# A change to a kernel

A Trainium2 kernel in Tile for eight cores. Each change is traced through the code before it is run; then its result is given, and at the end why.

## The inputs

From the reference program:

~~~python
D_MODEL = 1024
BATCH = 1
SEQ = 256
DEPTH = 1
GRID_W = 64
CTX_LEN = 256
D_MIX = D_MODEL
N_MIXERS = 4
W_GROUP = D_MIX // N_MIXERS
N_SUB = 4
D_SUB = W_GROUP // N_SUB
OFF_A_X = 0
OFF_A_G = W_GROUP
OFF_B = 2 * W_GROUP
OFF_C = 3 * W_GROUP
OFF_D = 4 * W_GROUP
D_IN = 6 * W_GROUP
RG_CONV = 4
RG_C = 8.0
POOL_WINDOWS = (2, 4, 8, 16)
CONF_KERNEL = 31
N_EXPERTS = 32
TOP_K = 4
D_FF = D_MODEL
SWIGLU_LIMIT = 7.0
SWIGLU_ALPHA = 1.702
MOE_BLOCK = 256
EPS = 1e-6
kernel_name = "hybrid_rglru_pool_fourier_conformer_moe_dit"
_first_inputs = setup_float32
_narrow_inputs = setup_float32
~~~

The reference program's inputs, by name, type and shape, before any split over the cores:

~~~text
x: bfloat16 [1, 256, 1024]
c: bfloat16 [1, 1024]
ctx: bfloat16 [1, 256, 1024]
c_ctx: bfloat16 [1024]
w_mod: bfloat16 [1, 1024, 6144]
b_mod: bfloat16 [1, 6144]
norm1_g: bfloat16 [1, 1024]
norm2_g: bfloat16 [1, 1024]
w_in: bfloat16 [1, 1024, 1536]
b_in: bfloat16 [1, 1536]
conv_a_w: bfloat16 [1, 2, 4, 256]
conv_a_b: bfloat16 [1, 2, 256]
w_rg_r: bfloat16 [1, 2, 4, 64, 64]
b_rg_r: bfloat16 [1, 2, 4, 64]
w_rg_i: bfloat16 [1, 2, 4, 64, 64]
b_rg_i: bfloat16 [1, 2, 4, 64]
rg_lambda: bfloat16 [1, 2, 256]
w_pool: bfloat16 [1, 4, 64, 64]
b_pool: bfloat16 [1, 4, 64]
pool_scale: bfloat16 [1, 256]
w_four: bfloat16 [1, 4, 64, 64]
b_four: bfloat16 [1, 4, 64]
conv_d_w: bfloat16 [1, 31, 256]
conv_d_b: bfloat16 [1, 256]
ln_d_g: bfloat16 [1, 256]
ln_d_b: bfloat16 [1, 256]
w_pw: bfloat16 [1, 256, 256]
b_pw: bfloat16 [1, 256]
w_out: bfloat16 [1, 1024, 1024]
b_out: bfloat16 [1, 1024]
w_router: bfloat16 [1, 1024, 32]
b_router: bfloat16 [1, 32]
w_gu: bfloat16 [1, 32, 1024, 2048]
b_gu: bfloat16 [1, 32, 2048]
w_down: bfloat16 [1, 32, 1024, 1024]
b_down: bfloat16 [1, 32, 1024]
final_norm_g: bfloat16 [1024]
~~~

## The kernel

This version passes the check below. Parts that the changes do not touch are left out, as marked.

~~~python
import numpy as np
import ml_dtypes
import concourse.bass as bass
import concourse.tile as tile
from concourse import mybir
BF = mybir.dt.bfloat16
F32 = mybir.dt.float32
AF = mybir.ActivationFunctionType
ALU = mybir.AluOpType
AX = mybir.AxisListType
EPS = 1e-6
ALL8 = [list(range(8))]
C8 = ("core_a", "core_b", "hbm")
C4 = ("core_a", "core_b")
CAP = 128
def input_shard_spec():
    return {
        "w_mod": (None, None, C8),
        "b_mod": (None, C8),
        "conv_a_w": (None, None, None, C4),
        "conv_a_b": (None, None, C4),
        "w_rg_r": (None, None, C4, None, None),
# ... lines 23 to 41 left out
    }
def _pos():
    q = 256
    omega = 1.0 / (10000.0 ** (np.arange(q, dtype=np.float32) / q))
    t = np.arange(256)
    def emb(p):
        ang = p.astype(np.float32)[:, None] * omega[None, :].astype(np.float32)
        return np.concatenate([np.sin(ang), np.cos(ang)], -1)
    return np.concatenate([emb(t // 64), emb(t % 64)], -1).astype(np.float32)
def _bf(a):
    return np.ascontiguousarray(np.asarray(a, dtype=np.float32).astype(ml_dtypes.bfloat16))
def _tiles(a):
    n = a.shape[0] // 128
    return a.reshape(n, 128, -1).transpose(1, 0, 2)
def _consts():
    c = {}
    ps = _pos()
# ... lines 59 to 61 left out
    for g in range(4):
# ... lines 63 to 66 left out
        for i in range(256):
            m[lo[i]:hi[i], i] = 1.0 / (hi[i] - lo[i])
            m[i, i] -= 1.0
        bands.append(_tiles(m))
    c["band"] = _bf(np.stack([bands[p // 2] for p in range(8)]).reshape(8, 128, 512))
    ang = 2 * np.pi * ((t[:, None] * t[None, :]) % 256) / 256
# ... lines 73 to 75 left out
    cc, sc = np.cos(a64) / 8.0, -np.sin(a64) / 8.0
    ident = np.eye(128)
    tri = np.triu(np.ones((128, 128)), 1)
    ones = np.ones((128, 128))
    iota = np.broadcast_to(np.arange(128)[None, :], (128, 128))
    cent = np.concatenate([np.eye(64) - 1 / 64.0] * 2, 0)
    j64 = np.full((128, 64), 1 / 64.0)
    sel = np.zeros((128, 2, 32))
    for p in range(128):
        for n in range(2):
            sel[p, n, 2 * (p % 16) + n] = 1
    sel = sel.reshape(128, 64)
    c["cA"] = _bf(np.concatenate([ident, tri, ones, iota, cent, j64, np.concatenate([cc] * 2, 0),
                                  np.concatenate([sc] * 2, 0), sel], 1))
    pair = np.zeros((128, 128), np.float32)
    for p in range(128):
# ... lines 92 to 96 left out
def kernel(tc, ins, outs):
    nc = tc.nc
    out = outs[0]
    cst = _consts()
    dram = {k: nc.inline_tensor(v, name="k_" + k) for k, v in cst.items()}
    V, S, G, T, SP = nc.vector, nc.scalar, nc.gpsimd, nc.tensor, nc.sync
    pid_v = V.partition_id()
    pid_s = SP.partition_id()
    SET0, SET6 = "exp_and_others", "natural_log_exp_and_others"
    with tc.sbuf_pool(name="per", bufs=1) as per, tc.sbuf_pool(name="wts", bufs=28) as wts:
        ear_cm = tc.sbuf_pool(name="ear", bufs=1)
        ear = ear_cm.__enter__()
        late = []
        def pt(shape, dt, name, tag=None):
            kw = dict(tag=tag) if tag else {}
            return per.tile(shape, dt, name=name, **kw)
        def et(shape, dt, name, tag=None):
            kw = dict(tag=tag) if tag else {}
            return ear.tile(shape, dt, name=name, **kw)
        def lt_(shape, dt, name, tag=None):
            kw = dict(tag=tag) if tag else {}
            return late[0].tile(shape, dt, name=name, **kw)
        rows8 = lambda a: a.rearrange("(k p) -> k p", p=128)
        rowsC = pt([22, 128], BF, "rowsC")
        rowsN = pt([18, 128], BF, "rowsN")
        rowsA = pt([8, 128], BF, "rowsA")
        rowsD = pt([16, 128], BF, "rowsD")
        rowsE = pt([5, 128], BF, "rowsE")
        rowsI = pt([6, 128], BF, "rowsI")
        S.dma_start(out=rowsC[0:8, :], in_=rows8(ins["c"][0, :]))
        cA = pt([128, 832], BF, "cA")
        S.dma_start(out=rowsC[8:16, :], in_=rows8(ins["c_ctx"][:]))
        S.dma_start(out=cA[:], in_=dram["cA"][:, :])
        S.dma_start(out=rowsC[16:22, :], in_=rows8(ins["b_mod"][0, :]))
        S.preload_act_table_set(SET0)
        V.memset(rowsN[:], 0.0)
        V.memset(rowsD[:], 0.0)
        V.memset(rowsE[:], 0.0)
        wrw = pt([128, 2, 64], BF, "wrw")
        G.dma_start(out=rowsA[0:4, :].rearrange("j (d c) -> j d c", d=2), in_=ins["conv_a_w"][0].rearrange("d j c -> j d c"))
        G.dma_start(out=rowsA[4:5, :], in_=ins["conv_a_b"].rearrange("o d c -> o (d c)"))
        G.dma_start(out=rowsA[5:6, :], in_=ins["b_rg_r"].rearrange("o d s c -> o (d s c)"))
        G.dma_start(out=rowsA[6:7, :], in_=ins["b_rg_i"].rearrange("o d s c -> o (d s c)"))
        G.dma_start(out=rowsA[7:8, :], in_=ins["rg_lambda"].rearrange("o d c -> o (d c)"))
        G.dma_start(out=wrw[:, 0, :], in_=ins["w_rg_r"].rearrange("o d s c e -> (o d s c) e"))
        G.dma_start(out=wrw[:, 1, :], in_=ins["w_rg_i"].rearrange("o d s c e -> (o d s c) e"))
        xb = et([128, 2, 1024], BF, "xb")
        cx = et([128, 2, 1024], BF, "cx")
        pos = et([128, 1536], BF, "pos")
        xin = ins["x"][0].rearrange("(n p) d -> n p d", p=128)
        cin = ins["ctx"][0].rearrange("(n p) d -> n p d", p=128)
        wm = ins["w_mod"][0].rearrange("(k p) c -> p k c", p=128)
        wmod = [et([128, 8, 256], BF, f"wmod{i}", tag=f"wm{i}") for i in range(3)]
        SP.dma_start(out=xb[:, 0, :], in_=xin[0])
        SP.dma_start(out=pos[:], in_=dram["pos"][:, :])
        SP.dma_start(out=xb[:, 1, :], in_=xin[1])
        for i in range(3):
            for h in range(2):
                SP.dma_start(out=wmod[i][:, 4 * h:4 * h + 4, :], in_=wm[:, 4 * h:4 * h + 4, 256 * i:256 * i + 256])
        for n in range(2):
            SP.dma_start(out=cx[:, n, :], in_=cin[n])
        win = et([128, 8, 9, 64], BF, "win")
        sub_s = pid_s // 2
        wv = ins["w_in"][0].rearrange("(k p) (g s c) -> p k g s c", p=128, g=6, s=4)
        biv = ins["b_in"].rearrange("o (g s c) -> o g s c", g=6, s=4)
        brow = pt([1, 64], BF, "brow")
        def load_win(i, g):
            SP.dma_start(out=win[:, :, i, :], in_=wv[:, :, g, bass.ds(sub_s, 1), :].rearrange("p k o c -> p k (o c)"))
        gu_t, dn_t = {}, {}
        def wpiece(kind, e, i):
            if kind == "gu":
                src = ins["w_gu"][0, e].rearrange("(k p) (g f c) -> p k g f c", p=128, g=2, f=4)
                for g in range(2):
                    w = wts.tile([128, 8, 256], BF, name=f"gu{e}{i}{g}", tag="w")
                    SP.dma_start(out=w[:], in_=src[:, :, g, i, :])
                    gu_t[e, i, g] = w
            elif e < 3:
                src = ins["w_down"][0, e].rearrange("(f p) n -> p f n", p=128)
                w = wts.tile([128, 2, 1024], BF, name=f"dn{e}{i}", tag="w")
                SP.dma_start(out=w[:], in_=src[:, 2 * i:2 * i + 2, :])
                dn_t[e, i] = w
            else:
                src = ins["w_down"][0, e].rearrange("(f p) n -> p f n", p=128)
                w = wts.tile([128, 8, 256], BF, name=f"dn{e}{i}", tag="w")
                SP.dma_start(out=w[:], in_=src[:, :, 256 * i:256 * i + 256])
                dn_t[e, i] = w
        seq = [("gu", 0, i) for i in range(4)] + [("gu", 1, 0)] + [("dn", 0, i) for i in range(4)]
        for e in (1, 2):
            seq += [("gu", e, i) for i in (1, 2, 3)] + [("gu", e + 1, 0)] + [("dn", e, i) for i in range(4)]
        seq += [("gu", 3, i) for i in (1, 2, 3)] + [("dn", 3, i) for i in range(4)]
        seq = iter(seq)
        def wnext(n=1):
            for _ in range(n):
                s = next(seq, None)
                if s is not None:
                    wpiece(*s)
        load_win(0, 0)
        SP.dma_start(out=rowsN[0:8, :], in_=rows8(ins["norm1_g"][0, :]))
        SP.dma_start(out=rowsI[:, 0:64], in_=biv[:, :, bass.ds(sub_s, 1), :].rearrange("q g o c -> (q g o) c"))
        load_win(7, 5)
        SP.dma_start(out=rowsD[:, 0:64], in_=ins["conv_d_w"][0, 0::2, :])
        SP.dma_start(out=rowsD[0:15, 64:128], in_=ins["conv_d_w"][0, 1::2, :])
        load_win(5, 4)
        load_win(2, 1)
        SP.dma_start(out=rowsE[0:1, 0:64], in_=ins["b_four"].rearrange("o s c -> o (s c)"))
        SP.dma_start(out=rowsE[0:1, 64:128], in_=ins["b_pool"].rearrange("o s c -> o (s c)"))
        load_win(3, 2)
        load_win(4, 3)
        SP.dma_start(out=brow[:], in_=biv[:, 3, bass.ds(sub_s, 1), :].rearrange("q o c -> q (o c)"))
        dft = pt([128, 2, 512], BF, "dft", tag="dft")
        SP.dma_start(out=dft[:], in_=dram["dft"][:, :, :])
        SP.dma_start(out=rowsE[1:2, 64:128], in_=ins["pool_scale"][:, :])
        SP.dma_start(out=rowsE[2:3, 64:128], in_=ins["conv_d_b"][:, :])
        band = pt([128, 2, 256], BF, "band")
        SP.dma_start(out=band[:], in_=dram["band"][bass.ds(pid_s, 1), :, :].rearrange("o p (n t) -> p (o n) t", n=2))
        SP.dma_start(out=rowsE[3:4, 64:128], in_=ins["ln_d_g"][:, :])
        SP.dma_start(out=rowsE[4:5, 64:128], in_=ins["ln_d_b"][:, :])
        wpf = pt([64, 2, 64], BF, "wpf")
        SP.dma_start(out=wpf[:, 0, :], in_=ins["w_pool"][0, 0])
        SP.dma_start(out=wpf[:, 1, :], in_=ins["w_four"][0, 0])
# ... lines 217 to 219 left out
        SP.dma_start(out=wo[0:64, 0::2, :], in_=wov[0:256, :].rearrange("(s c) n -> c s n", s=4))
        SP.dma_start(out=wo[64:128, 0::2, :], in_=wov[256:512, :].rearrange("(s c) n -> c s n", s=4))
        SP.dma_start(out=wo[0:64, 1::2, :], in_=wov[512:768, :].rearrange("(s c) n -> c s n", s=4))
        wnext()
        wod = pt([128, 2, 128], BF, "wod")
        SP.dma_start(out=wod[:], in_=wov[768:1024, :].rearrange("(j p) n -> p j n", p=128))
        wpw = pt([128, 2, 256], BF, "wpw")
        SP.dma_start(out=wpw[:], in_=ins["w_pw"][0].rearrange("(j p) n -> p j n", p=128))
        SP.dma_start(out=rowsN[8:16, :], in_=rows8(ins["norm2_g"][0, :]))
        wnext()
        SP.dma_start(out=rowsN[16:18, :], in_=rows8(ins["b_pw"][0, :]))
        bout = pt([1, 128], BF, "bout")
        SP.dma_start(out=bout[:], in_=ins["b_out"][:, :])
        wr = pt([128, 8, 32], BF, "wr")
        SP.dma_start(out=wr[:], in_=ins["w_router"][0].rearrange("(k p) e -> p k e", p=128))
        wnext()
        br = pt([1, 32], BF, "br")
        SP.dma_start(out=br[:], in_=ins["b_router"][:, :])
        bgr = pt([64, 128], BF, "bgr")
        SP.dma_start(out=bgr[:], in_=ins["b_gu"][0].rearrange("e (j p) -> (e j) p", p=128))
        bdn = pt([4, 1024], BF, "bdn")
        SP.dma_start(out=bdn[:], in_=ins["b_down"][0])
        wnext()
        fg = pt([128, 256], BF, "fg")
        for q in range(4):
            SP.dma_start(out=fg[32 * q:32 * q + 32, :], in_=ins["final_norm_g"][256 * q:256 * q + 256].unsqueeze(0).to_broadcast([32, 256]))
            if q % 2:
                wnext()
        pair = pt([128, 128], F32, "pair")
        SP.dma_start(out=pair[:], in_=dram["pair"][:, :])
        wnext(99)
        ident, tri, ones, iota = cA[:, 0:128], cA[:, 128:256], cA[:, 256:384], cA[:, 384:512]
        cent, j64 = cA[:, 512:576], cA[:, 576:640]
        ccm, scm, sel = cA[0:64, 640:704], cA[0:64, 704:768], cA[:, 768:832].rearrange("p (n m) -> p n m", n=2)
        one1 = ones[0:1, 0:1]
        with tc.psum_pool(name="psf", bufs=2) as ps:
            pA = ps.tile([128, 22], BF, name="pA", tag="tr")
            T.transpose(pA[:], rowsC[:], ident[0:22, 0:22])
            colC = pt([128, 22], F32, "colC")
            V.tensor_copy(colC[:], pA[:])
            sg = pt([128, 16], F32, "sg")
            S.activation(sg[:], colC[:, 0:16], AF.Tanh, scale=0.5)
            cT = pt([128, 2, 8], BF, "cT")
            V.scalar_tensor_tensor(cT[:].rearrange("p a k -> p (a k)"), sg[:], 1.0, colC[:, 0:16], ALU.add, ALU.mult)
            V.tensor_add(xb[:, :, 0:512], xb[:, :, 0:512], pos[:, 0:1024].rearrange("p (n d) -> p n d", n=2))
            V.tensor_add(xb[:, :, 512:1024], xb[:, :, 512:1024], pos[:, 1024:1536].unsqueeze(1).to_broadcast([128, 2, 512]))
            ssq = pt([128, 4], F32, "ssq")
            junk = et([128, 1024], BF, "junk")
# ... lines 268 to 270 left out
            S.preload_act_table_set(SET6)
            S.activation(junk[:], xb[:, 0, :], AF.Square, accum_out=ssq[:, 0:1])
            V.scalar_tensor_tensor(junk2[:], xb[:, 1, :], 1.0, xb[:, 1, :], ALU.mult, ALU.mult, accum_out=ssq[:, 1:2])
            rst = pt([128, 4], F32, "rst")
            S.activation(rst[:, 0:2], ssq[:, 0:2], AF.Ln, scale=1.0 / 1024, bias=epsb[:])
            S.activation(rst[:, 0:2], rst[:, 0:2], AF.Exp, scale=-0.5)
            pM = ps.tile([128, 6, 2], F32, name="pM", tag="mm")
            for j in range(6):
                for k in range(8):
                    T.matmul(pM[:, j, :], lhsT=wmod[j // 2][:, k, 128 * (j % 2):128 * (j % 2) + 128], rhs=cT[:, :, k], start=(k == 0), stop=(k == 7))
            xs = pt([128, 2, 128], BF, "xs")
            V.tensor_copy(xs[:], xb[:, :, bass.ds(pid_v * 128, 128)])
            uT = [et([128, 8, 256], BF, f"xT{a}") for a in range(2)]
            def norm_t(a, n, src, ev):
                V.tensor_scalar(src[:, n, :], src[:, n, :], rst[:, 2 * a + n:2 * a + n + 1], None, ALU.mult)
                pT = ps.tile([128, 8, 128], BF, name="pT", tag="tr")
                for k in range(8):
                    T.transpose(pT[:, k, :], src[:, n, 128 * k:128 * k + 128], ident)
                ev(uT[a][:, :, 128 * n:128 * n + 128], pT[:])
            norm_t(0, 0, xb, S.copy)
            norm_t(0, 1, xb, S.copy)
            modl = pt([128, 6, 2], F32, "modl")
            V.scalar_tensor_tensor(modl[:], pM[:], 0.5, colC[:, 16:22].unsqueeze(2).to_broadcast([128, 6, 2]), ALU.mult, ALU.add)
            modg = pt([128, 8, 12], F32, "modg")
            with tc.collective(replica_groups=ALL8, shared_outs=[modg[:]], sems=1) as cc:
                inc = cc.remote_dma_broadcast_einops(modg[:], modl[:].rearrange("p j a -> p (j a)"), remote_sem=cc.sems[0], repeat="R p f -> S p R f")
                cc.wait_inc(cc.sems[0], inc, acquire=[modg[:]])
            S.activation(junk[:], cx[:, 0, :], AF.Square, accum_out=ssq[:, 2:3])
            V.scalar_tensor_tensor(junk2[:], cx[:, 1, :], 1.0, cx[:, 1, :], ALU.mult, ALU.mult, accum_out=ssq[:, 3:4])
            S.activation(rst[:, 2:4], ssq[:, 2:4], AF.Ln, scale=1.0 / 1024, bias=epsb[:])
            S.activation(rst[:, 2:4], rst[:, 2:4], AF.Exp, scale=-0.5)
            norm_t(1, 0, cx, S.copy)
            norm_t(1, 1, cx, V.tensor_copy)
            pP = ps.tile([128, 8], BF, name="pP", tag="tr")
            T.transpose(pP[:], rowsA[:], ident[0:8, 0:8])
            colA = pt([128, 8], F32, "colA")
            V.tensor_copy(colA[:], pP[:])
            hb2 = pt([128, 2], F32, "hb2")
            V.tensor_scalar(hb2[:], colA[:, 5:7], 0.5, None, ALU.mult)
            sp = pt([128, 4], F32, "sp")
            S.activation(sp[:, 0:1], colA[:, 7:8], AF.Abs)
            S.activation(sp[:, 1:2], sp[:, 0:1], AF.Exp, scale=-1.0)
            S.activation(sp[:, 1:2], sp[:, 1:2], AF.Ln, bias=1.0)
            S.preload_act_table_set(SET0)
            V.tensor_scalar(sp[:, 2:3], colA[:, 7:8], -1.0, 0.0, ALU.mult, ALU.max)
            V.tensor_add(sp[:, 0:1], sp[:, 1:2], sp[:, 2:3])
            V.tensor_scalar(sp[:, 1:2], sp[:, 0:1], -4.0, None, ALU.mult)
            V.tensor_scalar(sp[:, 2:3], sp[:, 0:1], -8.0, None, ALU.mult)
            dga = pt([128, 4, 128], BF, "dga")
            for j in range(4):
                G.tensor_scalar(dga[:, j, :], ident, colA[:, j:j + 1], None, ALU.mult)
            wrg = pt([128, 2, 128], BF, "wrg")
            G.memset(wrg[:], 0.0)
# ... lines 324 to 332 left out
            pI = ps.tile([128, 16], BF, name="pI", tag="tr")
            V.tensor_copy(rowsI[:, 64:128], rowsI[:, 0:64])
            T.transpose(pI[:, 0:6], rowsI[:], ident[0:6, 0:6])
            T.transpose(pI[:, 8:16], rowsN[0:8, :], ident[0:8, 0:8])
            colI = pt([128, 16], F32, "colI")
            V.tensor_copy(colI[:, 0:6], pI[:, 0:6])
# ... lines 339 to 344 left out
            for a in (1, 0):
                V.scalar_tensor_tensor(G1[:, a, :], modv[:, 8:16, a], 1.0, colI[:, 8:16], ALU.add, ALU.mult)
            V.tensor_copy(sh1[:], modv[:, 0:8, :].rearrange("p k a -> p a k"))
            for a in (1, 0):
                for k in range(8):
                    u = uT[a][:, k, :]
                    if k % 8 in (2, 5):
                        S.activation(u, u, AF.Identity, bias=sh1[:, a, k:k + 1], scale=G1[:, a, k:k + 1])
                    elif k % 8 == 7:
                        G.tensor_scalar(u, u, G1[:, a, k:k + 1], sh1[:, a, k:k + 1], ALU.mult, ALU.add)
                    else:
                        V.tensor_scalar(u, u, G1[:, a, k:k + 1], sh1[:, a, k:k + 1], ALU.mult, ALU.add)
            pX = ps.tile([128, 2, 256], F32, name="pX", tag="mm")
            wsl = lambda k, g, w: win[:, k, g:g + w, :].rearrange("p g c -> p (g c)")
            KO = (0, 1, 3, 4, 6, 2, 5, 7)
            for a in (0, 1):
                for i, k in enumerate(KO):
                    T.matmul(pX[:, a, :], lhsT=wsl(k, 0, 2), rhs=uT[1 - a][:, k, :], start=(i == 0), stop=(i == 7))
                S.activation(xa[0:64, a, 4:260], pX[0:64, a, :], AF.Identity, bias=colI[0:64, 0:1])
                V.tensor_scalar(xa[64:128, a, 4:260], pX[64:128, a, ::-1], colI[64:128, 0:1], None, ALU.add)
            pd1 = ps.tile([128, 256], F32, name="pd1", tag="mm")
            pd2 = ps.tile([128, 256], F32, name="pd2", tag="mm")
            for k in range(8):
                T.matmul(pd2[:], lhsT=wsl(k, 7, 2), rhs=uT[0][:, k, :], start=(k == 0), stop=(k == 7))
            sd = pt([128, 256], F32, "sd")
            S.activation(sd[:], pd2[:], AF.Tanh, scale=0.5, bias=hbd[:])
            pcv = ps.tile([128, 2, 256], F32, name="pcv", tag="mc", bufs=1)
            for j in range(4):
                T.matmul(pcv[:], lhsT=dga[:, j, :], rhs=xa[:, :, 1 + j:257 + j], start=(j == 0), stop=(j == 3))
            xcb = pt([128, 512], BF, "xcb")
            S.activation(xcb[:], pcv[:].rearrange("p a t -> p (a t)"), AF.Identity, bias=colA[:, 4:5])
            for k in range(8):
                T.matmul(pd1[:], lhsT=wsl(k, 5, 2), rhs=uT[0][:, k, :], start=(k == 0), stop=(k == 7))
            V.tensor_single_scalar(sd[:], sd[:], 1.0, ALU.add)
            V.scalar_tensor_tensor(vp[0:64, 15:271], pd1[0:64, :], colI[0:64, 4:5], sd[0:64, :], ALU.add, ALU.mult)
            V.scalar_tensor_tensor(vp[64:128, 14:270], pd1[64:128, :], colI[64:128, 4:5], sd[64:128, :], ALU.add, ALU.mult)
            pr = ps.tile([128, 512], F32, name="pr", tag="mm")
            T.matmul(pr[:], lhsT=wrg[:, 0, :], rhs=xcb[:], start=True, stop=True)
            pi = ps.tile([128, 512], F32, name="pi", tag="mm")
            T.matmul(pi[:], lhsT=wrg[:, 1, :], rhs=xcb[:], start=True, stop=True)
            rg = pt([128, 512], F32, "rg")
            ig = pt([128, 512], F32, "ig")
            S.activation(rg[:], pr[:], AF.Tanh, scale=0.5, bias=hb2[:, 0:1])
            a2 = pt([128, 512], F32, "a2")
            av = pt([128, 512], F32, "av")
            S.activation(a2[:], rg[:], AF.Exp, scale=sp[:, 2:3], bias=sp[:, 2:3])
            S.activation(ig[:], pi[:], AF.Tanh, scale=0.5, bias=hb2[:, 1:2])
            pg = ps.tile([64, 256], F32, name="pg", tag="mc", bufs=1)
            for k in range(8):
                T.matmul(pg[:], lhsT=win[:, k, 2, :], rhs=uT[0][:, k, :], start=(k == 0), stop=(k == 7))
            ga = pt([64, 256], F32, "ga")
            V.tensor_scalar(ga[:], pg[:], colI[0:64, 1:2], None, ALU.add)
            g2 = pt([64, 256], F32, "g2")
            V.tensor_mul(g2[:], ga[:], ga[:])
            V.tensor_scalar(g2[:], g2[:], 0.044715, 1.0, ALU.mult, ALU.add)
            V.tensor_mul(g2[:], g2[:], ga[:])
            S.activation(g2[:], g2[:], AF.Tanh, scale=0.7978845608028654)
            S.activation(av[:], rg[:], AF.Exp, scale=sp[:, 1:2], bias=sp[:, 1:2])
            S.preload_act_table_set(SET6)
            V.tensor_single_scalar(a2[:], a2[:], 0.99999994, ALU.min)
            S.activation(a2[:], a2[:], AF.Ln, scale=-1.0, bias=1.0)
            S.activation(a2[:], a2[:], AF.Exp, scale=0.5)
            V.scalar_tensor_tensor(g2[:], g2[:], 1.0, ga[:], ALU.add, ALU.mult)
            V.tensor_scalar(ga[:], g2[:], 0.25, None, ALU.mult)
            V.scalar_tensor_tensor(ig[:], ig[:], 1.0, xcb[:], ALU.add, ALU.mult)
            xbc = pt([128, 2, 128], BF, "xbc")
            pbc = ps.tile([128, 2, 128], F32, name="pbc", tag="mm")
            for n in range(2):
                for k in range(8):
                    T.matmul(pbc[:, n, :], lhsT=uT[0][:, k, 128 * n:128 * n + 128], rhs=win[:, k, 3:5, :], start=(k == 0), stop=False)
                T.matmul(pbc[:, n, 64:128], lhsT=ones[0:1, :], rhs=brow[:], start=False, stop=True)
            S.copy(xbc[:], pbc[:])
            ear_cm.__exit__(None, None, None)
            pQ = ps.tile([128, 24], BF, name="pQ", tag="tr")
            T.transpose(pQ[:, 0:16], rowsD[:], ident[0:16, 0:16])
            T.transpose(pQ[:, 16:21], rowsE[:], ident[0:5, 0:5])
            colB = pt([128, 24], F32, "colB")
            V.tensor_scalar(colB[:, 0:16], pQ[:, 0:16], 0.5, None, ALU.mult)
            V.tensor_copy(colB[:, 16:21], pQ[:, 16:21])
            dg = pt([128, 16, 64], BF, "dg")
            G.tensor_mul(dg[:], cent.unsqueeze(1).to_broadcast([128, 16, 64]), colB[:, 0:16].unsqueeze(2).to_broadcast([128, 16, 64]))
            V.tensor_mul(a2[:], a2[:], ig[:])
            hs = pt([128, 512], F32, "hs")
            V.tensor_tensor_scan(hs[:], av[:], a2[:], 0.0, ALU.mult, ALU.add)
            hb = pt([64, 256], F32, "hb")
            V.tensor_copy(hb[:], hs[64:128, 256:512][:, ::-1])
            snd2 = pt([128, 2, 256], BF, "snd2")
            V.tensor_add(hb[:], hb[:], hs[0:64, 256:512])
            V.tensor_mul(snd2[0:64, 0, :], hb[:], ga[:])
            pv = ps.tile([128, 257], F32, name="pv", tag="mm")
            dbb = pt([128, 1], BF, "dbb")
            V.tensor_copy(dbb[64:128, :], colB[64:128, 18:19])
            T.matmul(pv[64:128, 256:257], lhsT=cent[64:128, :], rhs=dbb[64:128, :], start=True, stop=True)
            for m in range(16):
                T.matmul(pv[64:128, 0:256], lhsT=dg[:, m, :], rhs=vp[:, 2 * m:2 * m + 256], start=(m == 0), stop=(m == 15))
            vb = pt([128, 1], F32, "vb")
            V.tensor_copy(vb[64:128, :], pv[64:128, 256:257])
            vq = pt([128, 256], BF, "vq")
            S.activation(vq[64:128, :], pv[64:128, 0:256], AF.Square, bias=vb[64:128, :])
            vc = pt([128, 256], F32, "vc")
            V.tensor_scalar(vc[64:128, :], pv[64:128, 0:256], vb[64:128, :], None, ALU.add)
            pq = ps.tile([128, 256], F32, name="pq", tag="mm")
            T.matmul(pq[64:128, :], lhsT=j64[64:128, :], rhs=vq[64:128, :], start=True, stop=True)
            vr = pt([128, 256], F32, "vr")
            S.activation(vr[64:128, :], pq[64:128, :], AF.Ln, bias=epsb[64:128, :])
            S.activation(vr[64:128, :], vr[64:128, :], AF.Exp, scale=-0.5)
            V.tensor_mul(vc[64:128, :], vc[64:128, :], vr[64:128, :])
            V.tensor_scalar(vc[64:128, :], vc[64:128, :], colB[64:128, 19:20], colB[64:128, 20:21], ALU.mult, ALU.add)
            V.tensor_single_scalar(vr[64:128, :], vc[64:128, :], -43.0, ALU.max)
            S.activation(vr[64:128, :], vr[64:128, :], AF.Exp, scale=-1.0)
            S.activation(vr[64:128, :], vr[64:128, :], AF.Ln, bias=1.0)
            S.activation(vr[64:128, :], vr[64:128, :], AF.Exp, scale=-1.0)
            pb = ps.tile([64, 256], F32, name="pb", tag="mm")
            for n in range(2):
                T.matmul(pb[:], lhsT=xbc[:, n, 0:64], rhs=band[:, n, :], start=(n == 0), stop=(n == 1))
            pbs = pt([64, 256], BF, "pbs")
            V.tensor_copy(pbs[:], pb[:])
            py = ps.tile([128, 256], F32, name="py", tag="mm")
            T.matmul(py[64:128, :], lhsT=wpf[:, 0, :], rhs=pbs[:], start=True, stop=True)
            V.tensor_scalar(snd2[64:128, 0, :], py[64:128, :], colB[64:128, 16:17], colB[64:128, 17:18], ALU.add, ALU.mult)
            pcw = ps.tile([64, 2, 64], F32, name="pcw", tag="mc", bufs=1)
            T.matmul(pcw[:, 0, :], lhsT=ccm, rhs=wpf[:, 1, :], start=True, stop=True)
            T.matmul(pcw[:, 1, :], lhsT=scm, rhs=wpf[:, 1, :], start=True, stop=True)
            wcs = pt([64, 2, 64], BF, "wcs")
            V.tensor_copy(wcs[:], pcw[:])
            pc = ps.tile([64, 512], F32, name="pc", tag="mm")
            for n in range(2):
                T.matmul(pc[:], lhsT=xbc[:, n, 64:128], rhs=dft[:, n, :], start=(n == 0), stop=(n == 1))
            pcs = pt([64, 512], BF, "pcs")
            S.copy(pcs[:], pc[:])
            pyc = ps.tile([64, 256], F32, name="pyc", tag="mm")
            T.matmul(pyc[:], lhsT=wcs[:, 0, :], rhs=pcs[:, 0:256], start=True, stop=False)
            T.matmul(pyc[:], lhsT=wcs[:, 1, :], rhs=pcs[:, 256:512], start=False, stop=True)
            V.tensor_scalar(snd2[0:64, 1, :], pyc[:], colB[0:64, 16:17], None, ALU.add)
            V.tensor_mul(snd2[64:128, 1, :], vc[64:128, :], vr[64:128, :])
            late_cm = tc.sbuf_pool(name="late", bufs=1)
            late.append(late_cm.__enter__())
            snd = lt_([128, 256], BF, "snd")
            V.tensor_copy(snd[:], snd2[:, bass.ds(pid_v % 2, 1), :].rearrange("p o t -> p (o t)"))
# ... lines 484 to 487 left out
            pN = ps.tile([128, 18], BF, name="pN", tag="tr")
            T.transpose(pN[:], rowsN[:], ident[0:18, 0:18])
            colN = pt([128, 18], F32, "colN")
            V.tensor_copy(colN[:], pN[:])
            G2 = pt([128, 8], F32, "G2")
            V.scalar_tensor_tensor(G2[:], modv[:, 32:40, 0], 1.0, colN[:, 8:16], ALU.add, ALU.mult)
            sh2 = pt([128, 8], F32, "sh2")
            V.tensor_copy(sh2[:], modv[:, 24:32, 0])
# ... lines 496 to 498 left out
            pwT = ps.tile([128, 2, 256], BF, name="pwT", tag="tr")
            for i in range(2):
                for j in range(2):
                    T.transpose(pwT[:, j, 128 * i:128 * i + 128], wpw[:, i, 128 * j:128 * j + 128], ident)
            wpT = lt_([128, 2, 256], BF, "wpT")
            V.tensor_copy(wpT[:], pwT[:])
            pwd = ps.tile([128, 4, 128], F32, name="pwd", tag="mm")
# ... lines 506 to 509 left out
            pbo = ps.tile([128, 1], F32, name="pbo", tag="mm")
# ... lines 511 to 517 left out
            pxs = ps.tile([128, 256], BF, name="pxs", tag="tr")
            for n in range(2):
                T.transpose(pxs[:, 128 * n:128 * n + 128], xs[:, n, :], ident)
            xg = lt_([128, 256], F32, "xg")
            V.tensor_scalar(xg[:], pxs[:], bg[:], None, ALU.add)
            wrs = lt_([128, 32], F32, "wrs")
            V.tensor_copy(wrs[:], wr[:, bass.ds(pid_v, 1), :].rearrange("p o e -> p (o e)"))
# ... lines 525 to 527 left out
            plc = ps.tile([128, 32], F32, name="plc", tag="mm")
            for k in range(8):
                T.matmul(plc[:], lhsT=sh2b[:, k:k + 1].to_broadcast([128, 128]), rhs=wr[:, k, :], start=(k == 0), stop=False)
            T.matmul(plc[:], lhsT=ones[0:1, :], rhs=br[:], start=False, stop=True)
            lgc = lt_([128, 32], F32, "lgc")
            V.tensor_copy(lgc[:], plc[:])
            onef = lt_([128, 1], F32, "onef")
            V.memset(onef[:], 1.0)
            py2 = ps.tile([128, 256], F32, name="py2", tag="mm")
            for r in range(8):
                T.matmul(py2[:], lhsT=wo[:, r, :], rhs=yall[:, r, :], start=(r == 0), stop=(r == 7))
            x2T = lt_([128, 256], F32, "x2T")
            V.scalar_tensor_tensor(x2T[:], py2[:], selc[:, 0:1], xg[:], ALU.mult, ALU.add)
            x2q = lt_([128, 256], F32, "x2q", tag="x2q")
            S.activation(x2q[:], x2T[:], AF.Square)
            x2Tb = lt_([128, 2, 128], BF, "x2Tb")
            V.tensor_copy(x2Tb[:], x2T[:].rearrange("p (t n) -> p n t", n=2))
            plg = ps.tile([128, 2, 33], F32, name="plg", tag="mm")
            px2 = ps.tile([128, 2, 128], BF, name="px2", tag="tr")
            for n in range(2):
                T.matmul(plg[:, n, 0:32], lhsT=x2T[:, n::2], rhs=wrs[:], start=True, stop=True)
                T.matmul(plg[:, n, 32:33], lhsT=x2q[:, n::2], rhs=onef[:], start=True, stop=True)
                T.transpose(px2[:, n, :], x2Tb[:, n, :], ident)
            lgp = lt_([128, 66], F32, "lgp")
            V.tensor_copy(lgp[:], plg[:].rearrange("p n e -> p (n e)"))
            x2p = lt_([128, 256], BF, "x2p")
            S.copy(x2p[:], px2[:].rearrange("p n e -> p (n e)"))
            lga = pt([128, 8, 66], F32, "lga", tag="a2")
            x2a = lt_([128, 8, 256], BF, "x2a", tag="L4b")
            with tc.collective(replica_groups=ALL8, shared_outs=[lga[:], x2a[:]], sems=2) as cc:
# ... lines 558 to 561 left out
            pbg = ps.tile([128, 64], BF, name="pbg", tag="tr")
# ... lines 563 to 568 left out
            for hh in range(2):
                pg2 = ps.tile([128, 512], F32, name="pg2", tag="mm")
# ... lines 571 to 602 left out
            ppos = ps.tile([128, 2, 4], F32, name="ppos", tag="mm")
            T.matmul(ppos[:, 0, :], lhsT=tri, rhs=mkl[:, 0, :], start=True, stop=True)
            T.matmul(ppos[:, 1, :], lhsT=tri, rhs=mkl[:, 1, :], start=True, stop=False)
            T.matmul(ppos[:, 1, :], lhsT=ones, rhs=mkl[:, 0, :], start=False, stop=True)
            S.activation(x2r[:, 0, :, :], x2v[:, 0, :, :], AF.Copy, scale=rs2[:, 0:1])
            V.tensor_scalar(x2r[:, 1, :, :], x2v[:, 1, :, :], rs2[:, 1:2], None, ALU.mult)
            V.tensor_copy(loc[:, :, 2, :], ppos[:])
            P = pt([128, 2, 4, CAP], BF, "P", tag="av")
            for e in range(4):
                for n in range(2):
                    V.tensor_scalar(P[:, n, e, :], iota, loc[:, n, 2, e:e + 1], loc[:, n, 0, e:e + 1], ALU.is_equal, ALU.mult)
            for n in range(2):
                S.activation(ex[:, n, :], lt[:, n, :], AF.Exp, bias=nm[:, n:n + 1])
            xe = lt_([128, 8, 4 * CAP], BF, "xe", tag="L8")
            for h in range(2):
                cs = slice(2 * CAP * h, 2 * CAP * h + 2 * CAP)
                for k in range(8):
                    pe = ps.tile([128, 2 * CAP], F32, name="pe", tag="mm")
                    for n in range(2):
                        T.matmul(pe[:], lhsT=x2r[:, n, k, :], rhs=P[:, n, 2 * h:2 * h + 2, :].rearrange("p e c -> p (e c)"), start=(n == 0), stop=(n == 1))
                    if k % 2 == 0:
                        V.tensor_scalar(xe[:, k, cs], pe[:], G2[:, k:k + 1], sh2[:, k:k + 1], ALU.mult, ALU.add)
                    else:
                        S.activation(xe[:, k, cs], pe[:], AF.Identity, bias=sh2[:, k:k + 1], scale=G2[:, k:k + 1])
            S.preload_act_table_set(SET0)
            for n in range(2):
                V.scalar_tensor_tensor(ex[:, n, :], lt[:, n, :], m8[:, n, 3:4], ex[:, n, :], ALU.is_ge, ALU.mult, accum_out=ss[:, n:n + 1])
            V.reciprocal(ss[:], ss[:])
            PG = pt([128, 2, 4 * CAP + 4], BF, "PG", tag="a2")
# ... lines 632 to 638 left out
            PT = pt([128, 4, 256], BF, "PT", tag="hs")
            GT = lt_([4, 256], BF, "GT")
            for n in range(2):
                ptt = ps.tile([128, 4, 128], BF, name="ptt", tag="tr")
                for e in range(4):
                    T.transpose(ptt[:, e, :], PG[:, n, CAP * e:CAP * e + CAP], ident)
                V.tensor_copy(PT[:, :, 128 * n:128 * n + 128], ptt[:])
                pgt = ps.tile([4, 128], BF, name="pgt", tag="tr")
                T.transpose(pgt[:], PG[:, n, 4 * CAP:], ident)
                V.tensor_copy(GT[:, 128 * n:128 * n + 128], pgt[:])
        ys4 = lt_([128, 2, 2, 512], BF, "ys4", tag="L4a")
# ... lines 650 to 652 left out
        with tc.psum_pool(name="pse", bufs=1) as pse, tc.sbuf_pool(name="act", bufs=2) as actp:
            acc = [pse.tile([128, 512], F32, name=f"acc{i}") for i in range(4)]
            at_t, yb_t = {}, {}
            def gate_up(e, fq):
                if fq == 0:
                    at_t[e] = actp.tile([128, 8, CAP], BF, name="at")
                at = at_t[e]
                pgu = pse.tile([128, 2, 2, CAP], F32, name="pgu", tag="pgu", bufs=2)
# ... lines 661 to 666 left out
                gt = actp.tile([128, 2, CAP], F32, name="gt")
                up = actp.tile([128, 2, CAP], F32, name="up")
                sg2 = actp.tile([128, 2, CAP], F32, name="sg2")
                V.tensor_add(gt[:], pgu[:, 0, :, :], bgb(0))
                V.tensor_single_scalar(gt[:], gt[:], 7.0, ALU.min)
                S.activation(sg2[:], gt[:], AF.Tanh, scale=0.851)
                V.tensor_add(up[:], pgu[:, 1, :, :], bgb(1))
                V.tensor_scalar(up[:], up[:], -7.0, 7.0, ALU.max, ALU.min)
                V.scalar_tensor_tensor(up[:], up[:], 1.0, gt[:], ALU.add, ALU.mult)
                V.scalar_tensor_tensor(at[:, 2 * fq:2 * fq + 2, :], sg2[:], 1.0, up[:], ALU.add, ALU.mult)
            def down(e):
                yp = pse.tile([128, 2, 512], F32, name="yp", tag="yp")
                for f in range(8):
                    for dh in range(2):
                        T.matmul(yp[:, dh, :], lhsT=at_t[e][:, f, :], rhs=dn_t[e, f // 2][:, f % 2, 512 * dh:512 * dh + 512], start=(f == 0), stop=(f == 7))
                yb = actp.tile([128, 1024], BF, name="yb")
                for dh in range(2):
                    V.tensor_mul(yb[:, 512 * dh:512 * dh + 512], yp[:, dh, :], g2r[:, 512 * dh:512 * dh + 512])
                yb_t[e] = yb
            def combine(e):
                for n in range(2):
                    for dh in range(2):
                        T.matmul(acc[2 * n + dh][:], lhsT=PT[:, e, 128 * n:128 * n + 128], rhs=yb_t[e][:, 512 * dh:512 * dh + 512], start=False, stop=False)
# ... lines 690 to 701 left out
            yb = actp.tile([128, 1024], BF, name="yb")
            with tc.collective(replica_groups=ALL8, shared_outs=[yr4[:]], sems=2) as cc:
                for q in range(4):
                    qs = slice(256 * q, 256 * q + 256)
                    hs_ = slice(256 * (q % 2), 256 * (q % 2) + 256)
                    yq = pse.tile([128, 256], F32, name="yq", tag="pgu", bufs=2)
# ... lines 708 to 712 left out
                    if q % 2:
                        h = q // 2
                        S.copy(ysh[h][:, 0, :], acc[h][:])
                        V.tensor_copy(ysh[h][:, 1, :], acc[2 + h][:])
                        inc = cc.remote_dma_broadcast_einops(yrh[h].rearrange("p n d -> p (n d)"), ysh[h].rearrange("p n d -> p (n d)"), remote_sem=cc.sems[h], rearrange="R (S a) f -> S (R a) f")
                pz = pse.tile([128, 256], F32, name="pz", tag="yp")
# ... lines 719 to 723 left out
            for dq in range(4):
                for n in range(2):
                    T.matmul(pz[32 * dq:32 * dq + 32, :], lhsT=sel[:, n, :], rhs=yrh[dq // 2][:, n, 256 * (dq % 2):256 * (dq % 2) + 256], start=False, stop=(n == 1), tile_position=(0, 32 * dq))
            zq = lt_([128, 256], F32, "zq", tag="x2q")
            zs = lt_([128, 1], F32, "zs")
            S.activation(zq[:], pz[:], AF.Square, accum_out=zs[:])
            pzs = pse.tile([128, 1], F32, name="pzs", tag="pgu", bufs=2)
            T.matmul(pzs[:], lhsT=pair[:], rhs=zs[:], start=True, stop=True)
            zr = lt_([128, 1], F32, "zr")
            S.activation(zr[:], pzs[:], AF.Ln, scale=1.0 / 1024, bias=epsb[:])
            S.activation(zr[:], zr[:], AF.Exp, scale=-0.5)
            zo = lt_([128, 256], BF, "zo")
            V.scalar_tensor_tensor(zo[:], pz[:], zr[:], fg[:], ALU.mult, ALU.mult)
        zall = lt_([128, 8, 256], BF, "zall", tag="L8")
        with tc.collective(replica_groups=ALL8, shared_outs=[zall[:]], sems=1) as cc:
            inc = cc.remote_dma_broadcast_einops(zall[:], zo[:], remote_sem=cc.sems[0], repeat="R p f -> S p R f")
            cc.wait_inc(cc.sems[0], inc, acquire=[zall[:]])
        ov = out[0].rearrange("(r m) (q d) -> q m r d", m=32, q=4)
        for q in range(4):
            eng = (SP, S)[q % 2]
            eng.dma_start(out=ov[q], in_=zall[32 * q:32 * q + 32, :, :])
        late_cm.__exit__(None, None, None)
~~~

## The check

Each version is built for the chip and then run in the instruction-level simulator with its race detector on. The run must end, and the outputs must be finite and agree with the reference within bounds. A version can fail by a data race, a semaphore race, a deadlock, NaN or inf, wrong values, a read of memory that it has not written, or a refusal by the build. The simulator fills memory that was never written with NaN and refuses most reads of bytes that still belong to an earlier tile. Tile gives a tile its slot at its first write; tiles of one tag take their slots in the order in which the code first writes them, while other ready work may be reordered; a deadlock over slots is found when the kernel is built.

## Change 1, to the kernel above

~~~diff
--- before.py
+++ after.py
@@ -116,6 +116,15 @@
         def lt_(shape, dt, name, tag=None):
             kw = dict(tag=tag) if tag else {}
             return late[0].tile(shape, dt, name=name, **kw)
+        ms = tc.manual_schedule(engines={mybir.EngineType.Activation})
+        ms.__enter__()
+        SYNC = mybir.DependencyInfo(mybir.DependencyClass.Sync, mybir.DependencyReason.DATA)
+        flight = []
+        def wload(out, in_):
+            d = SP.dma_start(out=out, in_=in_)
+            if len(flight) >= 3:
+                tc.add_manual_dep(d.ins, flight[-3].ins.name, SYNC, reason="bounded weight stream")
+            flight.append(d)
         rows8 = lambda a: a.rearrange("(k p) -> k p", p=128)
         rowsC = pt([22, 128], BF, "rowsC")
         rowsN = pt([18, 128], BF, "rowsN")
@@ -123,10 +132,11 @@
         rowsD = pt([16, 128], BF, "rowsD")
         rowsE = pt([5, 128], BF, "rowsE")
         rowsI = pt([6, 128], BF, "rowsI")
+        identt = pt([128, 128], BF, "identt")
+        cA = pt([128, 704], BF, "cA")
+        S.dma_start(out=identt[:], in_=dram["cA"][:, 0:128])
         S.dma_start(out=rowsC[0:8, :], in_=rows8(ins["c"][0, :]))
-        cA = pt([128, 832], BF, "cA")
         S.dma_start(out=rowsC[8:16, :], in_=rows8(ins["c_ctx"][:]))
-        S.dma_start(out=cA[:], in_=dram["cA"][:, :])
         S.dma_start(out=rowsC[16:22, :], in_=rows8(ins["b_mod"][0, :]))
         S.preload_act_table_set(SET0)
         V.memset(rowsN[:], 0.0)
@@ -153,8 +163,8 @@
         for i in range(3):
             for h in range(2):
                 SP.dma_start(out=wmod[i][:, 4 * h:4 * h + 4, :], in_=wm[:, 4 * h:4 * h + 4, 256 * i:256 * i + 256])
-        for n in range(2):
-            SP.dma_start(out=cx[:, n, :], in_=cin[n])
+            if i < 2:
+                SP.dma_start(out=cx[:, i, :], in_=cin[i])
         win = et([128, 8, 9, 64], BF, "win")
         sub_s = pid_s // 2
         wv = ins["w_in"][0].rearrange("(k p) (g s c) -> p k g s c", p=128, g=6, s=4)
@@ -168,17 +178,17 @@
                 src = ins["w_gu"][0, e].rearrange("(k p) (g f c) -> p k g f c", p=128, g=2, f=4)
                 for g in range(2):
                     w = wts.tile([128, 8, 256], BF, name=f"gu{e}{i}{g}", tag="w")
-                    SP.dma_start(out=w[:], in_=src[:, :, g, i, :])
+                    wload(w[:], src[:, :, g, i, :])
                     gu_t[e, i, g] = w
             elif e < 3:
                 src = ins["w_down"][0, e].rearrange("(f p) n -> p f n", p=128)
                 w = wts.tile([128, 2, 1024], BF, name=f"dn{e}{i}", tag="w")
-                SP.dma_start(out=w[:], in_=src[:, 2 * i:2 * i + 2, :])
+                wload(w[:], src[:, 2 * i:2 * i + 2, :])
                 dn_t[e, i] = w
             else:
                 src = ins["w_down"][0, e].rearrange("(f p) n -> p f n", p=128)
                 w = wts.tile([128, 8, 256], BF, name=f"dn{e}{i}", tag="w")
-                SP.dma_start(out=w[:], in_=src[:, :, 256 * i:256 * i + 256])
+                wload(w[:], src[:, :, 256 * i:256 * i + 256])
                 dn_t[e, i] = w
         seq = [("gu", 0, i) for i in range(4)] + [("gu", 1, 0)] + [("dn", 0, i) for i in range(4)]
         for e in (1, 2):
@@ -200,6 +210,7 @@
         load_win(2, 1)
         SP.dma_start(out=rowsE[0:1, 0:64], in_=ins["b_four"].rearrange("o s c -> o (s c)"))
         SP.dma_start(out=rowsE[0:1, 64:128], in_=ins["b_pool"].rearrange("o s c -> o (s c)"))
+        SP.dma_start(out=cA[:], in_=dram["cA"][:, 128:832])
         load_win(3, 2)
         load_win(4, 3)
         SP.dma_start(out=brow[:], in_=biv[:, 3, bass.ds(sub_s, 1), :].rearrange("q o c -> q (o c)"))
@@ -248,9 +259,9 @@
         pair = pt([128, 128], F32, "pair")
         SP.dma_start(out=pair[:], in_=dram["pair"][:, :])
         wnext(99)
-        ident, tri, ones, iota = cA[:, 0:128], cA[:, 128:256], cA[:, 256:384], cA[:, 384:512]
-        cent, j64 = cA[:, 512:576], cA[:, 576:640]
-        ccm, scm, sel = cA[0:64, 640:704], cA[0:64, 704:768], cA[:, 768:832].rearrange("p (n m) -> p n m", n=2)
+        ident, tri, ones, iota = identt[:], cA[:, 0:128], cA[:, 128:256], cA[:, 256:384]
+        cent, j64 = cA[:, 384:448], cA[:, 448:512]
+        ccm, scm, sel = cA[0:64, 512:576], cA[0:64, 576:640], cA[:, 640:704].rearrange("p (n m) -> p n m", n=2)
         one1 = ones[0:1, 0:1]
         with tc.psum_pool(name="psf", bufs=2) as ps:
             pA = ps.tile([128, 22], BF, name="pA", tag="tr")
@@ -288,7 +299,7 @@
                     T.transpose(pT[:, k, :], src[:, n, 128 * k:128 * k + 128], ident)
                 ev(uT[a][:, :, 128 * n:128 * n + 128], pT[:])
             norm_t(0, 0, xb, S.copy)
-            norm_t(0, 1, xb, S.copy)
+            norm_t(0, 1, xb, V.tensor_copy)
             modl = pt([128, 6, 2], F32, "modl")
             V.scalar_tensor_tensor(modl[:], pM[:], 0.5, colC[:, 16:22].unsqueeze(2).to_broadcast([128, 6, 2]), ALU.mult, ALU.add)
             modg = pt([128, 8, 12], F32, "modg")
@@ -388,6 +399,7 @@
             a2 = pt([128, 512], F32, "a2")
             av = pt([128, 512], F32, "av")
             S.activation(a2[:], rg[:], AF.Exp, scale=sp[:, 2:3], bias=sp[:, 2:3])
+            V.tensor_single_scalar(a2[:], a2[:], 0.99999994, ALU.min)
             S.activation(ig[:], pi[:], AF.Tanh, scale=0.5, bias=hb2[:, 1:2])
             pg = ps.tile([64, 256], F32, name="pg", tag="mc", bufs=1)
             for k in range(8):
@@ -395,13 +407,12 @@
             ga = pt([64, 256], F32, "ga")
             V.tensor_scalar(ga[:], pg[:], colI[0:64, 1:2], None, ALU.add)
             g2 = pt([64, 256], F32, "g2")
-            V.tensor_mul(g2[:], ga[:], ga[:])
-            V.tensor_scalar(g2[:], g2[:], 0.044715, 1.0, ALU.mult, ALU.add)
-            V.tensor_mul(g2[:], g2[:], ga[:])
+            G.tensor_mul(g2[:], ga[:], ga[:])
+            G.tensor_scalar(g2[:], g2[:], 0.044715, 1.0, ALU.mult, ALU.add)
+            G.tensor_mul(g2[:], g2[:], ga[:])
+            S.activation(av[:], rg[:], AF.Exp, scale=sp[:, 1:2], bias=sp[:, 1:2])
             S.activation(g2[:], g2[:], AF.Tanh, scale=0.7978845608028654)
-            S.activation(av[:], rg[:], AF.Exp, scale=sp[:, 1:2], bias=sp[:, 1:2])
             S.preload_act_table_set(SET6)
-            V.tensor_single_scalar(a2[:], a2[:], 0.99999994, ALU.min)
             S.activation(a2[:], a2[:], AF.Ln, scale=-1.0, bias=1.0)
             S.activation(a2[:], a2[:], AF.Exp, scale=0.5)
             V.scalar_tensor_tensor(g2[:], g2[:], 1.0, ga[:], ALU.add, ALU.mult)
@@ -413,7 +424,7 @@
                 for k in range(8):
                     T.matmul(pbc[:, n, :], lhsT=uT[0][:, k, 128 * n:128 * n + 128], rhs=win[:, k, 3:5, :], start=(k == 0), stop=False)
                 T.matmul(pbc[:, n, 64:128], lhsT=ones[0:1, :], rhs=brow[:], start=False, stop=True)
-            S.copy(xbc[:], pbc[:])
+            V.tensor_copy(xbc[:], pbc[:])
             ear_cm.__exit__(None, None, None)
             pQ = ps.tile([128, 24], BF, name="pQ", tag="tr")
             T.transpose(pQ[:, 0:16], rowsD[:], ident[0:16, 0:16])
@@ -742,4 +753,5 @@
         for q in range(4):
             eng = (SP, S)[q % 2]
             eng.dma_start(out=ov[q], in_=zall[32 * q:32 * q + 32, :, :])
+        ms.__exit__(None, None, None)
         late_cm.__exit__(None, None, None)
~~~

### Trace

1. The diff in order.
 - A `manual_schedule` context over Activation is opened; `wload` chains each weight DMA to the one three earlier.
 - `cA` [128,832] becomes `identt` [128,128] plus `cA` [128,704]; `identt` is loaded first on the ACT queue, and the `cA` load moves to SP after the `b_pool` row.
 - The `cx` loads move inside the `wmod` loop.
 - Three weight loads go through `wload` (tag `w`, 28 slots).
 - The constant views shift by 128 columns.
 - The second `norm_t` evacuates by VectorE.
 - The `a2` clamp moves up; the gelu polynomial on `g2` moves to GpSimd; `av` Exp and `g2` Tanh swap.
 - `xbc` is evacuated by VectorE.
 - The manual context closes before `late_cm`.

2. Constant views. The inline array is ident 0:128, tri 128:256, ones 256:384, iota 384:512, cent 512:576, j64 576:640, cc 640:704, sc 704:768, sel 768:832. The load copies `dram["cA"][:, 128:832]`, 704 columns, into a 704-column tile. Subtracting 128 gives tri 0:128, ones 128:256, iota 256:384, cent 384:448, j64 448:512, ccm 512:576, scm 576:640 and sel 640:704. Every new slice agrees. Bytes per partition are 256 + 1408 = 1664, the same as 832 × 2 before, so space is unchanged.

3. Who writes these bytes before the first read? `identt` is written by `S.dma_start(out=identt[:], ...)` ahead of `T.transpose(pA[:], rowsC[:], ident[0:22, 0:22])`. `cA` is written by the SP DMA in the load section, which lies in the code before the views are made and before `one1`, `ones`, `cent` or `tri` is read. Tile records the read-after-write on each. Left-out lines may use these views through their names, and the names carry the right columns.

4. `cx` loads. `if i < 2:` stands in the body of `for i`, outside `for h`. Trips: i=0 loads `cx[:, 0, :]`, i=1 loads `cx[:, 1, :]`, i=2 loads none. Both halves are written once, before the `junk` Square and the `junk2` product read them.

5. The weight chain. At the first three calls `flight` has 0, 1 and 2 entries, so no edge. Call 4 has `flight[-3]` = call 1; the last, call 48 (32 gate/up tiles and 16 down tiles), points to call 45. The append follows the lookup, so there is no self-edge. Which way does the edge point? The first argument is the later DMA. The description of `issue_after` puts an edge "to" the earlier instruction "from" the later ones, so the later waits for the earlier. A backward reading would form a cycle with slots, but that usage does not support it.

6. Can that edge close a cycle with 28 slots? Call 29 reuses the slot of call 1 and needs its reader matmuls; call 29 also waits for call 26, which has its own slot. Call 48 needs slot 20's readers and call 45. The tag is already written in code order, so each edge points the same way as slot order. Call 1's readers in `gate_up(0, 0)` need no later weight. Other SP loads stand between the pieces and wait for none of them by data. The Trainium skill's DMA page says same-queue order does not order DMA completion; the edge is of class Sync, a wait on completion, so it is not relying on queue order.

7. ACT held in code order: can its head wait on something only a later ACT instruction frees? The PSUM tags decide this.
 - `mm` with two slots, by first write: pM, pX, pd2, pd1, pr, pi, pbc, pv, pq, pb. pd2 needs pM, read by `modl`; pd1 needs pX, read by the two `xa` writes; pr needs pd2, read by the `sd` Tanh; pi needs pd1, read by the `vp` writes; pbc needs pr, read by `rg`; pv needs pi, read by `ig`; pq needs pbc, read by `xbc`; pb needs pv, read by `vb`, `vq` and `vc`. Each reader precedes the next writer in the code.
 - `mc` with one slot: pcv, read by `xcb`, then pg, read by `ga`, then pcw.
 - `tr`: pA, the four pT, pP, pI, pQ are read by copies close behind.
 So code order is itself feasible on these tags. Parts of `gate_up`, the expert loop and lines 571 to 602 are left out, so their order on ACT rests on what is not printed; the printed part of `gate_up` writes `sg2` once and reads it before the next trip.

8. ACT DMAs. The four early loads on ACT depend on nothing. The output stores on ACT wait for `zall` from the collective, whose source `zo` needs `zr`, an earlier ACT instruction. The collective before it needs `ysh[h]`, written by an earlier `S.copy`. No printed line makes an ACT instruction wait on a later one, on its own core or a peer running the same order.

9. Activation tables. In code order: SET0 with Tanh; SET6 with Square, Ln, Exp; SET0 before `sd`, `rg`, `a2`, `ig`, `av`, `g2`; SET6 before the `a2` Ln. The swap of `av` and `g2` stays inside SET0, which has exp and tanh.

10. The `a2` clamp. `a2` is written by Exp, clamped in place by VectorE, then read by Ln with `scale=-1.0, bias=1.0`. The order Exp, min, Ln holds by data, so 1 − 0.99999994 stays positive and Ln stays finite.

11. GpSimd on `g2`. The Trainium skill's PSUM page bars GpSimd from PSUM. `pg` is still read by `V.tensor_scalar(ga[:], pg[:], ...)`; the moved lines touch only `ga` and `g2`, fp32 [64,256] in SBUF. The formula is unchanged: ga², × 0.044715 + 1, × ga. Elementwise work stays on each core's own partitions, and Tile adds the waits. The Tanh reads after the third one.

12. VectorE evacuations. `norm_t(0, 1, xb, V.tensor_copy)` reads bf16 PSUM [128,8,128] and writes SBUF, the same call form as in `norm_t(1, 1, cx, ...)`. `V.tensor_copy(xbc[:], pbc[:])` casts fp32 PSUM to bf16 SBUF, one PSUM input, matching shapes [128,2,128]. Bank ordering against TensorE comes from Tile.

13. Context exits. `ear_cm.__exit__` runs inside the manual context at its old place, after the last read of `win` and `uT`; late tiles take that memory by tracked release. `ms` closes before `late_cm`. Whether a left-out line rebinds `ms` cannot be seen.

14. Weighing up. No printed line breaks values, bytes or ordering. The riskiest access is the late-loaded `cA`, closed by the single SP load of columns 128:832 ahead of every view. The remaining risk is ACT code order against left-out lines, or a builder refusal of the new context. The forecast is a pass.

Verdict before the run: it passes the check (chance of passing: 80 in 100).

### Result

The version passed the check.

## Why change 1 passed

A near version produced NaN or inf:

~~~text
concourse.bass_interp.WorkerFailure: Worker process crashed during simulation: 1 (exit code 1), 2 (exit code 1), 3 (exit code 1), 4 (exit code 1), 5 (exit code 1), 6 (exit code 1), 7 (exit code 1), 8 (exit code 1)
Worker 1 raised bass_rust.NonfiniteError: dt.float32@a2_552_set:[[512, 128], [1, 512]]_acted has 177 nonfinite elements, 0.27008056640625%
(The other workers' errors are in this exception's `raised`, and on stderr.)
~~~

From that version to this one:

~~~diff
--- before.py
+++ after.py
@@ -400,4 +400,5 @@
             av = pt([128, 512], F32, "av")
             S.activation(a2[:], rg[:], AF.Exp, scale=sp[:, 2:3], bias=sp[:, 2:3])
+            V.tensor_single_scalar(a2[:], a2[:], 0.99999994, ALU.min)
             S.activation(ig[:], pi[:], AF.Tanh, scale=0.5, bias=hb2[:, 1:2])
             pg = ps.tile([64, 256], F32, name="pg", tag="mc", bufs=1)
@@ -415,5 +416,4 @@
             S.activation(a2[:], a2[:], AF.Ln, scale=-1.0, bias=1.0)
             S.activation(a2[:], a2[:], AF.Exp, scale=0.5)
-            V.tensor_single_scalar(a2[:], a2[:], 0.99999994, ALU.min)
             V.scalar_tensor_tensor(g2[:], g2[:], 1.0, ga[:], ALU.add, ALU.mult)
             V.tensor_scalar(ga[:], g2[:], 0.25, None, ALU.mult)
~~~

The place where this could most easily break is the domain of `S.activation(a2[:], a2[:], AF.Ln, scale=-1.0, bias=1.0)`, which computes ln(1 − a2). The preceding Exp takes `sp[:, 2:3]` as scale and bias, so its argument is −8·softplus·(tanh + 1). Where that is close to zero the fp32 result can reach 1, or above it by table error, and the logarithm receives zero or less.

`V.tensor_single_scalar(a2[:], a2[:], 0.99999994, ALU.min)` keeps 1 − a2 at or above about 6e-8. The change moves it from directly before the Ln to directly after the Exp. `a2` has no other access between those places, so Tile's write and read dependencies still order Exp, min, Ln.

The near version has the same min after the Ln and the second Exp, too late. Its message names `a2` with 177 nonfinite elements, which is 0.27008% of 128 × 512 = 65,536. The writing instruction is likely the Ln; the message does not print its function.

The deciding rule is the logarithm's domain, read from the code; the message names the buffer, and the repair, which moves only this min, bears it out.

The trace in hindsight. Step 10 decided it: "The order Exp, min, Ln holds by data" is the property the near version lost. Recounted: the constant offsets, 1664 bytes, 48 weight tiles (32 plus 16), and slot 20 for call 48 all hold.

Step 14 ranked the late `cA` load as the riskiest access; the near version's run puts the failure at the clamp instead, which step 10 had closed.

Steps 6, 7 and 13 leaned in part on lines left out, and step 5 took the direction of the manual edge from a neighbouring description. The pass settles for the simulator and the build the open doubts about that direction, the fixed ACT order and the new context; a run on a chip was not run.

To carry over. When a change moves a clamp on a buffer updated in place, check that it still lies after the write that can leave the domain and before the logarithm that needs it.
